# A change to a kernel

A Trainium2 kernel in raw Bass. Each change is traced through the code before it is run; then its result is given, and at the end why.

## The inputs

From the reference program:

~~~python
D_MODEL = 1024
BATCH = 1
SEQ = 1024
DEPTH = 1
CHUNK = 64
Q_BLOCK = 128
EPS = 1e-6
POOL_WIDTH = D_MODEL // 4
POOL_WINDOWS = (2, 4, 8, 16)
POOL_GROUPS = len(POOL_WINDOWS)
POOL_GROUP = POOL_WIDTH // POOL_GROUPS
GLA_WIDTH = D_MODEL // 4
GLA_HEADS = 4
GLA_HEAD_DIM = GLA_WIDTH // GLA_HEADS
GLA_GATE_RANK = 16
GLA_TAU = 16.0
FOX_WIDTH = D_MODEL - POOL_WIDTH - GLA_WIDTH
FOX_HEAD_DIM = 64
FOX_HEADS = FOX_WIDTH // FOX_HEAD_DIM
D_FF = ((-(-8 * D_MODEL // 3)) + 255) // 256 * 256
IN_SIZES = (POOL_WIDTH,
            GLA_WIDTH, GLA_WIDTH, GLA_WIDTH, GLA_WIDTH,
            GLA_GATE_RANK,
            FOX_WIDTH, FOX_WIDTH, FOX_WIDTH,
            FOX_HEADS)
IN_WIDTH = sum(IN_SIZES)
N_MIXERS = 3
PLE_DIM = 256
MLA_HEADS = 16
MLA_Q_LORA = 384
MLA_KV_LORA = 256
MLA_NOPE = 64
MLA_ROPE = 32
MLA_V = 64
MLA_WIDTH = MLA_HEADS * MLA_V
MLA_IN = MLA_Q_LORA + MLA_KV_LORA + MLA_ROPE + MLA_WIDTH
ROPE_THETA = 10000.0
CONV_WIDTH = 3
CONV_DIM = D_MODEL
def setup_inputs(seed=0):
    out = dict(first_inputs(seed))
    for name, value in second_inputs(seed + 1).items():
        if name != "x":
            out[name + "_2"] = value
    return out
def setup_inputs(seed=0):
    import zlib
    import numpy as np
    out = dict(_drawn_inputs(seed))
    spreads = {}
    factors = {'ln1': 3.611,
     'b_a': 4.171,
     'gla_gn': 8.0,
     'ln2': 4.472,
     'ln_f': 2.897,
     'norm_g_2': 8.0,
     'mla_q_norm_2': 8.0,
     'mla_kv_norm_2': 8.0,
     'p_2': 4.55,
     'ple_proj_2': 4.549,
     'ple_gate_2': 8.0}
    for name, (base, spread) in spreads.items():
        noise = np.random.default_rng([zlib.crc32(name.encode()), seed]).standard_normal(out[name].shape)
        drawn = base * np.exp(spread * noise) if base else spread * noise
        out[name] = __import__('jax').numpy.asarray(drawn.astype(out[name].dtype))
    for name, factor in factors.items():
        out[name] = (out[name] * factor).astype(out[name].dtype)
    return out
~~~

## The kernel

This version passes the check below. Parts that the changes do not touch are left out, as marked.

~~~python
from contextlib import ExitStack
import numpy as np
import concourse.bass as bass
from concourse import mybir
F32 = mybir.dt.float32
F32R = mybir.dt.float32r
BF16 = mybir.dt.bfloat16
U32 = mybir.dt.uint32
I32 = mybir.dt.int32
ALU = mybir.AluOpType
ACT = mybir.ActivationFunctionType
LN_EXP = "natural_log_exp_and_others"
AX_X = mybir.AxisListType.X
P = 128
# ... lines 15 to 24 left out
FOX_H = 8
HD = 64
# ... lines 27 to 41 left out
U_REST = U_FQK + FOX_H
assert len(U_FV) == FOX_H // 2
# ... lines 44 to 69 left out
def build(nc, wpack, xT, pT, vecs, consts, pos, outT, f_rows):
    with ExitStack() as ctx:
        def sem(name):
            return ctx.enter_context(nc.semaphore(name))
# ... lines 74 to 117 left out
        PS = ctx.enter_context(nc.psum_tensor("ps", [P, 8, HALF], F32))
# ... lines 119 to 151 left out
        def project(pe, slot, kts, hi, lo, dst, done=True, halves=(0, 1)):
# ... lines 153 to 177 left out
        def project_by_half(pe, units, hi, lo, arrived, together):
            def part(u, dst, half, kt):
# ... lines 180 to 186 left out
            for half in range(2):
                if together[half]:
                    for kt in range(DT):
                        arrived(half, kt)
                        for u, dst in units:
                            part(u, dst, half, kt)
                else:
                    for i, (u, dst) in enumerate(units):
                        for kt in range(DT):
                            if i == 0:
                                arrived(half, kt)
                            part(u, dst, half, kt)
        def norm_sum_pe(pe, s, n_ssq, src, col=0):
            s.wait(pe, "ssq", n_ssq)
            for b in range(DT):
                last = nc.tensor.matmul(PS[:, 7, col + b:col + b + 1], src[:, b * P:(b + 1) * P], ones[:, 0:1],
                                        start=True, stop=True)
            return last
        def norm_spread_pe(pe, s, src, bank):
            s.wait(pe, "diag", 1)
            for half in range(2):
                last = nc.tensor.matmul(PS[:, bank + half, :], ones[:, :], src[:, half * HALF:(half + 1) * HALF],
# ... lines 209 to 213 left out
        def norm_root(act, s, width, col=0):
            s.wait(act, "ms", 1)
            nc.scalar.activation(rt[:, 0:DT], PS[:, 7, col:col + DT], ACT.Sqrt, bias=eps, scale=1.0 / width)\
# ... lines 217 to 229 left out
        def norm_scaled(s, dst, src, gain):
            if gain is None:
                return nc.vector.tensor_tensor(dst, src, flat(PS[:, 4:6, :]), ALU.mult)
            return nc.vector.scalar_tensor_tensor(dst, src, gain, flat(PS[:, 4:6, :]), ALU.mult, ALU.mult)
        def norm_split_dve(dve, s, n, src, gain, hi, lo):
            for k in range(n + 1):
                if k < n:
                    if k >= 2:
                        s.wait(dve, "lo", k - 1)
                    norm_scaled(s, tmp[k % 2][:, :], src(k), gain(k)).then_inc(s["h"], 1)
                if k >= 1:
                    s.wait(dve, "hi", k)
                    nc.vector.tensor_tensor(lo(k - 1), tmp[(k - 1) % 2][:, :], hi(k - 1).bitcast(F32), ALU.subtract)\
                        .then_inc(s["lo"], 1)
        def norm_split_act(act, s, tiles, hi):
            for k in tiles:
                s.wait(act, "h", k + 1)
                nc.scalar.activation(hi(k), tmp[k % 2][:, :], ACT.Copy).then_inc(s["hi"], 1)
# ... lines 248 to 259 left out
        def half_root(act, s, half):
            s.wait(act, "ms", half + 1)
            nc.scalar.activation(rt[:, half * 4:half * 4 + 4], PS[:, 7, half * 4:half * 4 + 4], ACT.Sqrt, bias=eps, scale=1.0 / D)\
# ... lines 263 to 270 left out
        def half_split_dve(dve, s, half, k, gain):
# ... lines 272 to 277 left out
            if k >= 1:
                s.wait(dve, "hi", half * DT + k)
                nc.vector.tensor_tensor(h_lo[:, k - 1, c], tmp[(k - 1) % 2][:, c], h_hi[:, k - 1, c].bitcast(F32), ALU.subtract)\
                    .then_inc(s["lo"], 1)
        def half_split_act(act, s, half, k):
            s.wait(act, "h", half * DT + k + 1)
            nc.scalar.activation(h_hi[:, k, cols(half)], tmp[k % 2][:, cols(half)], ACT.Copy).then_inc(s["hi"], 1)
# ... lines 285 to 306 left out
        def halved_dve(dve, first, added, s, after, residual=None, sums=((ssq, sq),)):
            def add(i, c, src, u, n, j):
                if residual is not None:
                    return residual(i, c, n, j)
                dve.wait_ge(unit_done, u + 3)
                tile = flat(x[:, bass.ds(i, 1), c])
                nc.vector.tensor_tensor(tile, src, tile, ALU.add).then_inc(added, 1)
            def total(c, n):
                for i, (whole, part) in enumerate(sums):
# ... lines 316 to 318 left out
                    nc.vector.tensor_tensor(whole[:, c], whole[:, c], part[:, c], ALU.add).then_inc(s["ssq"], 1)
            for whole, _ in sums:
                nc.vector.memset(whole[:, :], 0.0).then_inc(s["ssq"], 1)
            for i, src in enumerate((pjA, pjB)):
                add(i, slice(0, T), flat(src), first + i, i, i)
# ... lines 324 to 332 left out
        def halved_act(act, added, added0, s, after, gate=None):
            def square(i, c, src, j, n):
                if gate is not None:
                    gate(src, c, j, n)
                act.wait_ge(added, n + (added0 + 1))
                nc.scalar.activation(sq[:, c], flat(x[:, bass.ds(i, 1), c]), ACT.Square).then_inc(s["sq"], 1)
            for i, src in enumerate((pjA, pjB)):
                square(i, slice(0, T), flat(src), i, i)
# ... lines 341 to 392 left out
        def residual_dve(dve, first, added, added0, s=None, ssq_first=True):
            if s is not None:
                nc.vector.memset(ssq[:, :], 0.0).then_inc(s["ssq"], 1)
            with dve.Fori(0, DT // 2) as it:
                for j, src in enumerate((pjA, pjB)):
                    tile = flat(x[:, bass.ds(it * 2 + j, 1), :])
                    dve.wait_ge(unit_done, it * 2 + (first + j + 3))
                    nc.vector.tensor_tensor(tile, flat(src), tile, ALU.add).then_inc(added, 1)
                    if s is not None:
# ... lines 402 to 404 left out
        def residual_squares(act, added, added0, s):
            with act.Fori(0, DT // 2) as it:
                for j in range(2):
                    act.wait_ge(added, it * 2 + (added0 + j + 3))
                    nc.scalar.activation(sq[:, :], flat(x[:, bass.ds(it * 2 + j, 1), :]), ACT.Square).then_inc(s["sq"], 1)
        class Attention:
            def __init__(self, k, heads, rows_max, rows, mask):
                self.k, self.heads, self.rows_max, self.rows, self.mask = k, heads, rows_max, rows, mask
                self.s_ready = sem(f"{k}_s_ready")
                self.exp_done = sem(f"{k}_exp_done")
                self.p_hi_done = sem(f"{k}_p_hi_done")
                self.p_lo_done = sem(f"{k}_p_lo_done")
                self.pv_hi = sem(f"{k}_pv_hi")
                self.pv_done = sem(f"{k}_pv_done")
                self.vt_ready = sem(f"{k}_vt_ready")
                self.vT_done = sem(f"{k}_vT_done")
                self.vaug_done = sem(f"{k}_vaug_done")
                self.mp_ready = sem(f"{k}_mp_ready")
                self.max_done = sem(f"{k}_max_done")
                self.mT_ready = sem(f"{k}_mT_ready")
                self.cneg_done = sem(f"{k}_cneg_done")
                self.hi_done = sem(f"{k}_hi_done")
                self.lo_done = sem(f"{k}_lo_done")
                self.rope_done = sem(f"{k}_rope_done")
                self.ln_done = sem(f"{k}_ln_done")
                self.r0_done = sem(f"{k}_r0_done")
                self.newton = sem(f"{k}_newton")
                self.norm_done = sem(f"{k}_norm_done")
                self.mx_done = sem(f"{k}_mx_done")
                self.setup = sem(f"{k}_setup")
                self.row_in = [sem(f"{k}_row_in{b}") for b in range(2)]
        PIECES = []
        for half in range(2):
            for j in range(4 * (half + 1)):
                d = j * P - half * HALF
                PIECES.append((half, j, min(max(d, 0), 256), d))
        N_PIECES = len(PIECES)
        LAST_OF_HALF = (3, N_PIECES - 1)
        S_BANK, O_BANK = (4, 5), (6, 7)
        MAX_BANK = ((0, 0), (1, 0), (2, 0), (3, 0), (2, 4), (0, 2), (2, 5), (0, 6))
        MAX_AFTER = {4: (0, 1), 5: (2, 3), 6: (4,), 7: (5,), 8: (6,), 9: (7,)}
        N_MAX = len(MAX_BANK)
        V_BANK, M_BANK = 2, 3
        Pt = [at(f"probs{s}", R_W + 8192 + 2048 * s, [P, HALF]) for s in range(4)]
        P_lo = [at(f"probs_lo{s}", R_W + 8192 + 2048 * s, [P, HALF], F32R) for s in range(4)]
        ln_sum = at("ln_sum", R_W, [P, HALF])
        r0 = at("r0", R_W + 2048, [P, HALF])
        newton = at("newton", R_W + 4096, [P, HALF])
        rec = at("rec", R_W + 6144, [P, HALF])
        def max_width(i):
            w = max(256, (i % 4 + 1) * P)
            return w, i // 4 * HALF + w
        def buffers(k, q_at, klo_at, vaug_at, vlo_at, phi_at):
            q_hi = [at(f"{k}_q_hi{b}", q_at + 4096 * b, [P, T], F32R) for b in range(2)]
            q_lo = [at(f"{k}_q_lo{b}", q_at + 8192 + 4096 * b, [P, T], F32R) for b in range(2)]
            k_hi = [at(f"{k}_k_hi{b}", q_at + 16384 + 4096 * b, [P, T], F32R) for b in range(2)]
            k_lo = [at(f"{k}_k_lo{b}", klo_at + 4096 * b, [P, T], F32R) for b in range(2)]
            vaug = [at(f"{k}_vaug{b}", vaug_at + 4096 * b, [P, DT, P], F32R) for b in range(2)]
            v_lo = [at(f"{k}_v_lo{b}", vlo_at + 2048 * b, [P, DT, HD], F32R) for b in range(2)]
            p_hi = [at(f"{k}_p_hi{s}", phi_at + 2048 * s, [P, HALF], F32R) for s in range(2)]
            return (q_hi, q_lo, k_hi, k_lo, vaug), v_lo, p_hi
        def score_pe(pe, A, n, b, g):
            q_hi, q_lo, k_hi, k_lo, vaug = A.bufs
            half, j, off, d = PIECES[g]
            bank = S_BANK[g % 2]
            out = PS[:, bank, 0:HALF - off]
            t = slice(half * HALF + off, (half + 1) * HALF)
# ... lines 472 to 479 stand in the diff
                m = masks[:, A.mask + 1, P - extra:2 * P]
                last = nc.tensor.matmul(PS[:, bank, 0:P + extra], ident_bf[:, :], m, start=False, stop=True)
            last.then_inc(A.s_ready, 1)
        def value_pe(pe, A, n, b, g):
            half, j, off, d = PIECES[g]
            if j == 0 and not (isinstance(n, int) and n == 0):
                pe.wait_ge(A.norm_done, n * 2 + (half - 1))
            pe.wait_ge(A.p_hi_done, n * N_PIECES + (g + 1))
            p = A.p_hi[g % 2][:, 0:HALF - off]
            nc.tensor.matmul(PS[:, O_BANK[half], off:HALF], A.bufs[4][b][:, j, :], p, start=(j == 0), stop=False)
            nc.tensor.matmul(PS[0:HD, O_BANK[half], off:HALF], A.v_lo[b][:, j, :], p, start=False, stop=False).then_inc(A.pv_hi, 1)
        def value_low_pe(pe, A, n, b, g):
            half, j, off, d = PIECES[g]
            pe.wait_ge(A.p_lo_done, n * N_PIECES + (g + 3))
            nc.tensor.matmul(PS[:, O_BANK[half], off:HALF], A.bufs[4][b][:, j, :], P_lo[g % 4][:, 0:HALF - off],
                             start=False, stop=(g in LAST_OF_HALF)).then_inc(A.pv_done, 1)
        def vtrans_pe(pe, A, n, src):
            pe.wait_ge(A.vT_done, n + 1)
            pe.wait_ge(A.max_done, n * N_MAX + 7)
            for j in range(DT):
                dst, part = PS[:, V_BANK, j * HD:(j + 1) * HD], src[0:HD, j * P:(j + 1) * P]
                if j == 0:
                    nc.tensor.matmul(dst, part, ident[0:HD, 0:HD], start=True, stop=True)
                else:
                    last = nc.tensor.transpose(dst, part, ident[0:HD, 0:HD])
            last.then_inc(A.vt_ready, 1)
        def max_pe(pe, A, n, b, i):
            q_hi, _, k_hi, _, _ = A.bufs
            r = slice(0, A.rows_max)
            bank, reduced = MAX_BANK[i]
            if reduced:
                pe.wait_ge(A.max_done, n * N_MAX + reduced)
            queries = q_hi[b][r, i * P:(i + 1) * P]
            if i >= 4:
                nc.tensor.matmul(PS[:, bank, :], queries, k_hi[b][r, 0:HALF], start=True, stop=True)
            w, c, d = max_width(i)[0], i // 4, i % 4 * P
            nc.tensor.matmul(PS[:, bank + c, 0:w], queries, k_hi[b][r, c * HALF:c * HALF + w], start=True, stop=False)
            nc.tensor.matmul(PS[:, bank + c, d:w], ident_bf[:, :], masks[:, A.mask, 0:w - d], start=False, stop=True)\
                .then_inc(A.mp_ready, 1)
        def max_row_pe(pe, A, n):
            pe.wait_ge(A.mx_done, n + 1)
            nc.tensor.transpose(PS[0:DT, M_BANK, 0:P], mx[:, 0:DT], ident[:, :]).then_inc(A.mT_ready, 1)
        def exp_act(act, A, n, g):
            half, j, off, d = PIECES[g]
            scores = PS[:, S_BANK[g % 2], 0:HALF - off]
# ... lines 525 to 530 left out
        def low_pool(pool, A, n, g):
            off = PIECES[g][2]
            w = slice(0, HALF - off)
            pool.wait_ge(A.exp_done, n * N_PIECES + (g + 1))
            nc.gpsimd.tensor_tensor(P_lo[g % 4][:, w], Pt[g % 4][:, w], A.p_hi[g % 2][:, w].bitcast(F32), ALU.subtract)\
                .then_inc(A.p_lo_done, 1)
        def rough_act(act, A, n, half):
            act.wait_ge(A.pv_done, n * N_PIECES + (LAST_OF_HALF[half] + 1 + 4))
            if half == 1 or not (isinstance(n, int) and n == 0):
                act.wait_ge(A.norm_done, n * 2 + half)
            nc.scalar.activation(ln_sum[0:HD, :], PS[HD:P, O_BANK[half], :], ACT.Ln).then_inc(A.ln_done, 1)
            act.wait_ge(A.ln_done, n * 2 + (half + 1))
            nc.scalar.activation(r0[0:HD, :], ln_sum[0:HD, :], ACT.Exp, scale=-1.0).then_inc(A.r0_done, 1)
        def norm_half_dve(dve, A, n, b, half, tile, gate):
            dve.wait_ge(A.r0_done, n * 2 + (half + 1))
            steps = 3 if gate else 2
            seq = n * (2 * steps) + half * steps
            rows = slice(HD * b, HD * b + HD)
            if half == 1 or not (isinstance(n, int) and n == 0):
                dve.wait_ge(A.newton, seq)
                dve.wait_ge(A.norm_done, n * 2 + half)
            nc.vector.tensor_tensor(newton[0:HD, :], PS[HD:P, O_BANK[half], :], r0[0:HD, :], ALU.mult).then_inc(A.newton, 1)
            dve.wait_ge(A.newton, seq + 1)
            nc.vector.scalar_tensor_tensor(rec[rows, :], newton[0:HD, :], -2.0, r0[0:HD, :], ALU.add, ALU.mult).then_inc(A.newton, 1)
            dve.wait_ge(A.newton, seq + 2)
            dst = flat(mix[rows, bass.ds(tile, 1), half * HALF:(half + 1) * HALF])
            if gate:
                nc.vector.tensor_tensor(rec[rows, :], rec[rows, :], dst, ALU.mult).then_inc(A.newton, 1)
                dve.wait_ge(A.newton, seq + 3)
            nc.vector.scalar_tensor_tensor(dst, PS[0:HD, O_BANK[half], :], -1.0, rec[rows, :], ALU.mult, ALU.mult).then_inc(A.norm_done, 1)
        def max_dve(dve, A, n, i):
            dve.wait_ge(A.mp_ready, n * N_MAX + (i + 1))
            bank = MAX_BANK[i][0]
            nc.vector.reduce_max(mx[:, i:i + 1], flat(PS[:, bank:bank + 2, :])[:, 0:max_width(i)[1]] if i >= 4 else
                                 PS[:, bank, 0:max_width(i)[1]], AX_X).then_inc(A.max_done, 1)
        def negate_dve(dve, A, n):
            dve.wait_ge(A.max_done, (n + 1) * N_MAX)
            nc.vector.tensor_scalar(mx[:, 0:8], mx[:, 0:8], -1.0, None, ALU.mult).then_inc(A.mx_done, 1)
        def vaug_dve(dve, A, n, b):
            dve.wait_ge(A.vt_ready, n + 1)
            v = PS[:, V_BANK, :].rearrange("p (j e) -> p j e", e=HD)
            nc.vector.tensor_copy(A.bufs[4][b][:, :, 0:HD], v).then_inc(A.vaug_done, 1)
            dve.wait_ge(A.vaug_done, n * 2 + 1)
            nc.vector.tensor_tensor(A.v_lo[b][:, :, :], v, A.bufs[4][b][:, :, 0:HD].bitcast(F32), ALU.subtract).then_inc(A.vaug_done, 1)
        def max_row_dve(dve, A, n):
            dve.wait_ge(A.mT_ready, n + 1)
            nc.vector.tensor_copy(c_neg[:, :], PS[0:DT, M_BANK, 0:P]).then_inc(A.cneg_done, 1)
# ... lines 578 to 586 stand in the diff
        mla_vT = at("mla_vT", R_W + 16384, [HD, T])
        def attend_pe(pe, A, n, b, after=()):
            for g in range(N_PIECES):
                value_pe(pe, A, n, b, g)
                if g:
                    value_low_pe(pe, A, n, b, g - 1)
                if g + 2 < N_PIECES:
                    pe.wait_ge(A.exp_done, n * N_PIECES + (g + 1))
                    score_pe(pe, A, n, b, g + 2)
                if after and g < N_PIECES - 1:
                    after(g)
            value_low_pe(pe, A, n, b, N_PIECES - 1)
            if after:
                after(N_PIECES - 1)
        def step_pe(pe, A, n, b, turn, project_head, vT):
            prev = None if isinstance(n, int) and n == 0 else n - 1
            def first_scores():
                if isinstance(n, int) and n == 1 and A is mla:
                    pe.wait_ge(mla_constants, 8)
                if prev is not None:
                    pe.wait_ge(A.row_in[1 - b], 16 * turn if b == 0 else turn * 16 + 16)
                    score_pe(pe, A, prev, 1 - b, 0)
                    score_pe(pe, A, prev, 1 - b, 1)
            def maxima(g):
# ... lines 611 to 617 stand in the diff
                    if i == 2:
                        pe.wait_ge(A.vT_done, n + 1)
                    max_pe(pe, A, n, b, i)
                if g == N_PIECES - 1:
                    vtrans_pe(pe, A, n, vT)
                    max_row_pe(pe, A, n)
            project_head(pe, n, b, first_scores)
            if prev is not None:
                attend_pe(pe, A, prev, 1 - b, maxima)
            else:
                for g in range(N_PIECES):
                    maxima(g)
        def last_pe(pe, A):
            pe.wait_ge(A.row_in[1], 16 * (A.heads // 2))
            for g in range(2):
                score_pe(pe, A, A.heads - 1, 1, g)
            attend_pe(pe, A, A.heads - 1, 1)
        def step_act(act, A, n, b, turn, prepare):
            prev = None if isinstance(n, int) and n == 0 else n - 1
            todo = prepare(act, n, b, turn)
            for g in range(N_PIECES):
                if prev is not None:
                    exp_act(act, A, prev, g)
                if g in todo:
                    todo[g]()
                if g == 6 and prev is not None:
                    rough_act(act, A, prev, 0)
            if prev is not None:
                rough_act(act, A, prev, 1)
            max_row_act(act, A, n, b, turn)
        def last_act(act, A, split=None):
            for g in range(N_PIECES):
                exp_act(act, A, A.heads - 1, g)
                if g == 6:
                    rough_act(act, A, A.heads - 1, 0)
                if split is not None and g >= N_PIECES - 2:
                    act.wait_ge(A.norm_done, 2 * (A.heads - 2))
                    split(g - (N_PIECES - 2))
            rough_act(act, A, A.heads - 1, 1)
            if split is not None:
                for k in range(2, DT - 1):
                    split(k)
        def step_dve(dve, A, n, b, turn, prepare, tile0, gate):
            prev = None if isinstance(n, int) and n == 0 else n - 1
            prepare(dve, n, b)
            tile = turn + (tile0 - (b == 0))
            for i in range(N_MAX):
                max_dve(dve, A, n, i)
                if i == 3 and prev is not None:
# ... lines 667 to 670 left out
            if prev is not None:
                norm_half_dve(dve, A, prev, 1 - b, 1, tile, gate)
        def steps(eng, A, step):
            for b in range(2):
                step(b, b, 0)
            with eng.Fori(1, A.heads // 2) as turn:
                for b in range(2):
                    step(turn * 2 + b, b, turn)
# ... lines 679 to 683 left out
        FR = slice(32, 32 + FOX_H)
# ... lines 685 to 719 left out
        def small_dve(dve):
# ... lines 721 to 725 left out
            dve.wait_ge(f_log, 3)
            dve.wait_ge(f_y, 2)
            nc.vector.tensor_tensor(f_t[0][FR, :], f_t[2][FR, :], f_t[0][FR, :], ALU.subtract).then_inc(f_sum, 1)
            dve.wait_ge(f_sum, 1)
            nc.vector.tensor_tensor_scan(f_t[1][FR, :], f_one[FR, :], f_t[0][FR, :], 0.0, ALU.mult, ALU.add).then_inc(f_sum, 1)
            dve.wait_ge(f_sum, 2)
            nc.vector.tensor_copy(f_hi[FR, :], f_t[1][FR, :]).then_inc(f_sum, 1)
            dve.wait_ge(f_sum, 3)
            nc.vector.tensor_tensor(f_lo[FR, :], f_t[1][FR, :], f_hi[FR, :].bitcast(F32), ALU.subtract).then_inc(f_sum, 1)
        def small_act(act):
            act.wait_ge(unit_done, U_SMALL + 3)
            bf = vec[FR, V_BF:V_BF + 1]
            act.wait_ge(f_y, 1)
            nc.scalar.activation(f_t[1][FR, :], flat(pjA)[FR, :], ACT.Abs, bias=bf).then_inc(f_log, 1)
            act.wait_ge(f_log, 1)
            nc.scalar.activation(f_t[2][FR, :], f_t[1][FR, :], ACT.Exp, scale=-1.0).then_inc(f_log, 1)
            act.wait_ge(f_log, 2)
            nc.scalar.activation(f_t[2][FR, :], f_t[2][FR, :], ACT.Ln, bias=one[FR, :]).then_inc(f_log, 1)
            act.wait_ge(f_sum, 4)
            act.dma_start(f_rows[0, :, :], f_hi[FR, :].bitcast(F32)).then_inc(f_stored, 16)
            act.dma_start(f_rows[1, :, :], f_lo[FR, :].bitcast(F32)).then_inc(f_stored, 16)
        one = small_const[:, K_EPS - K_CNT + 1:K_EPS - K_CNT + 2]
        def fox_values_pe(pe):
            pe.wait_ge(w_split, U_FV[1] + 3)
            project(pe, U_FV[1] % 2, range(DT), h_hi, h_lo, FV_BANKS[1])
        FV_BANKS = (pjB, PS[:, 4:6, :], pjB, PS[:, 6:8, :])
        def fox_values_act(act, i):
            act.wait_ge(unit_done, U_FV[i] + 3)
            nc.scalar.activation(mix[:, i, :], flat(FV_BANKS[i]), ACT.Copy).then_inc(fv_read, 1)
        def fox_project(pe, n, b, first_scores):
            if isinstance(n, int) and n == 0:
                pe.wait_ge(f_y, 1)
                pe.wait_ge(f_log, 1)
                pe.wait_ge(w_split, U_FQK0 + 3)
                project(pe, U_FQK0 % 2, range(DT), h_hi, h_lo, pjA)
                for i in range(2, FOX_H // 2):
                    pe.wait_ge(w_split, U_FV[i] + 3)
                    if i == 2:
                        pe.wait_ge(fv_read, 1)
                    project(pe, U_FV[i] % 2, range(DT), h_hi, h_lo, FV_BANKS[i])
                return
            pe.wait_ge(w_split, n + (U_FQK + 3))
            project(pe, (U_FQK + b) % 2, range(DT), h_hi, h_lo, pjA, done=False, halves=(0,))
            first_scores()
            project(pe, (U_FQK + b) % 2, range(DT), h_hi, h_lo, pjA, halves=(1,))
        def fox_prepare_act(act, n, b, turn):
# ... lines 772 to 804 stand in the diff
            pool.wait_ge(rope_s, ROPE_STEPS)
            q_hi, q_lo, k_hi, k_lo, vaug = fox.bufs
# ... lines 807 to 815 stand in the diff
        MIX_ORDER = (4, 5, 6, 7, 0, 1, 2, 3)
        def mix_hi_act(k, hi_done):
            nc.scalar.activation(hi_tile(k), mix[:, k, :], ACT.Copy).then_inc(hi_done, 1)
        def mix_lo_dve(dve, k, i, hi_done, lo_done):
            dve.wait_ge(hi_done, i + 1)
            nc.vector.tensor_tensor(mix_lo[:, k, :], mix[:, k, :], hi_tile(k).bitcast(F32), ALU.subtract).then_inc(lo_done, 1)
        def pool_dve(dve):
            dve.wait_ge(rest_read, 2)
            count = [0]
            def shifted(dst, src, w):
                nc.vector.tensor_copy(dst[:, :, 0:w], src[:, :, 0:w])
                nc.vector.tensor_tensor(dst[:, :, w:T], src[:, :, w:T], src[:, :, 0:T - w], ALU.add).then_inc(pool_step, 1)
                count[0] += 1
                dve.wait_ge(pool_step, count[0])
            u = z8[:, 0:2, :]
            shifted(s2, u, 1)
            shifted(s4, s2, 2)
            s8_ = s8[:, :].rearrange("p (a n) -> p a n", a=1)
            shifted(s8_, s4[:, 1:2, :], 4)
            shifted(s2[:, 1:2, :], s8_, 8)
            cnt = small_const[:, 0:32].rearrange("p (c n) -> p c n", c=2)
            for c, r, src, w in ((0, 0, s2[:, 0, :], 2), (0, HD, s4[:, 0, :], 4), (1, 0, s8[:, :], 8), (1, HD, s2[:, 1, :], 16)):
                rows = slice(r, r + HD)
                nc.vector.tensor_tensor(src[rows, 0:16], src[rows, 0:16], cnt[rows, c, :], ALU.mult).then_inc(pool_step, 1)
                count[0] += 1
                nc.vector.scalar_tensor_tensor(z8[rows, c, 16:T], src[rows, 16:T], 1.0 / w, z8[rows, c, 16:T],
                                               ALU.mult, ALU.subtract)
                dve.wait_ge(pool_step, count[0])
                last = nc.vector.tensor_tensor(z8[rows, c, 0:16], src[rows, 0:16], z8[rows, c, 0:16], ALU.subtract)
            last.then_inc(pool_d, 1)
        def pool_pe(pe):
            pe.wait_ge(pool_d, 1)
            pe.wait_ge(g_act, 2)
            for c in range(2):
                for half in range(2):
                    last = nc.tensor.matmul(PS[:, 4 + 2 * c + half, :], vec[:, V_WPOOL + P * c:V_WPOOL + P * c + P],
                                            z8[:, c, half * HALF:(half + 1) * HALF], start=True, stop=True)
            last.then_inc(pool_mm, 1)
        def pool_act(act):
            act.wait_ge(pool_mm, 1)
            for c in range(2):
                nc.scalar.activation(mix[:, c, :], psflat(4 + 2 * c, 2), ACT.Copy, scale=vec[:, V_PS + c:V_PS + c + 1]).then_inc(pool_out, 1)
        def by_chunk(ap):
            return ap.rearrange("p c (n t) -> p (c n) t", t=CHUNK)
        def chunk_col(col):
            return by_chunk(bcum[:, :, :])[:, :, col:col + 1].to_broadcast([P, 2 * NCH, CHUNK])
# ... lines 862 to 879 left out
        def rest_pe(pe):
            for i in range(N_REST):
# ... lines 882 to 885 left out
                if i == 0:
                    pe.wait_ge(small_read, 1)
                    pe.wait_ge(fox.norm_done, 2 * FOX_H)
# ... lines 889 to 939 left out
        def rest_act(act):
# ... lines 941 to 945 left out
            nc.scalar.activation(tau(g1), tau(g1), ACT.Exp, scale=-1.0).then_inc(g_act, 1)
# ... lines 947 to 949 left out
            def store(i, fn=ACT.Copy):
# ... lines 951 to 957 left out
            nc.scalar.activation(tau(e_q), tau(g1), ACT.Exp, scale=inv).then_inc(g_act, 1)
            act.wait_ge(g_act, 5)
            nc.scalar.activation(tau(g1), tau(g1), ACT.Exp, scale=-inv).then_inc(g_act, 1)
            nc.scalar.activation(tau(g0), tau(bcum), ACT.Exp, scale=inv).then_inc(g_act, 1)
            nc.scalar.activation(dec[:, :], by_chunk(bcum[:, :, :])[:, :, CHUNK - 1], ACT.Exp, scale=inv).then_inc(g_act, 1)
# ... lines 963 to 967 left out
            nc.scalar.activation(tau(g0), tau(g0), ACT.Exp, scale=inv).then_inc(g_act, 1)
# ... lines 969 to 972 left out
            nc.scalar.activation(kd_tok[:, :, :, :].rearrange("p a c n -> p (a c n)"), psflat(4, 4), ACT.Copy).then_inc(g_ktok, 1)
            store(8, ACT.Silu)
            act.wait_ge(g_vt, 1)
            nc.scalar.activation(v_tok[:, :, :, :].rearrange("p a c n -> p (a c n)"), psflat(4, 4), ACT.Copy).then_inc(g_vtok, 1)
            store(9, ACT.Silu)
        def gla_act(act):
# ... lines 979 to 982 left out
            nc.scalar.activation(tau(gla_o), psflat(4, 4), ACT.Copy).then_inc(g_o1, 1)
# ... lines 984 to 988 left out
            for c in range(2):
# ... lines 990 to 992 left out
                nc.scalar.activation(gla_y[:, c, :], gla_ln[:, c, :], ACT.Exp, scale=-0.5).then_inc(g_act, 1)
# ... lines 994 to 996 left out
        def gla_dve(dve):
# ... lines 998 to 1005 left out
            nc.vector.tensor_tensor(tau(g0), tau(g0), tau(g1), ALU.subtract).then_inc(g_dve, 1)
# ... lines 1007 to 1010 left out
            nc.vector.tensor_tensor(by_chunk(g1[:, :, :]), by_chunk(bcum[:, :, :]), chunk_col(CHUNK // 2 - 1), ALU.subtract).then_inc(g_dve, 1)
# ... lines 1012 to 1020 left out
            nc.vector.tensor_tensor(by_chunk(g0[:, :, :]), chunk_col(CHUNK - 1), by_chunk(bcum[:, :, :]), ALU.subtract).then_inc(g_dve, 1)
# ... lines 1022 to 1066 left out
            for c, src in enumerate((pjA, pjB)):
                dve.wait_ge(g_inter, c + 1)
                nc.vector.tensor_tensor(gla_o[:, c, :], flat(src), gla_o[:, c, :], ALU.add).then_inc(g_o, 1)
# ... lines 1070 to 1119 left out
        def mlp_act(act):
            for c, fc in enumerate(MLP_CHUNKS):
                with act.Fori(0, fc) as f:
# ... lines 1123 to 1126 left out
                    nc.scalar.activation(flat(a_hi[:, bass.ds(f, 1), :]), tmp[1][:, :], ACT.Copy).then_inc(a_split_hi, 1)
                if c == len(MLP_CHUNKS) - 1:
                    two_norms_act(act)
        def mlp_dve(dve):
            for c, fc in enumerate(MLP_CHUNKS):
                with dve.Fori(0, fc) as f:
# ... lines 1133 to 1137 left out
                    nc.vector.tensor_tensor(flat(a_lo[:, bass.ds(f, 1), :]), tmp[1][:, :],
                                            flat(a_hi[:, bass.ds(f, 1), :]).bitcast(F32), ALU.subtract).then_inc(a_split_lo, 1)
# ... lines 1140 to 1160 left out
        def two_norms_act(act):
            def squares(i, c, n):
                act.wait_ge(dn_added, LAST0 + n + 1)
                nc.scalar.activation(sq[:, c], x[:, i, c], ACT.Square).then_inc(N3["sq"], 1)
                nc.scalar.activation(sq2[:, c], x[:, i, c], ACT.Square, scale=vec[:, V_LNF + i:V_LNF + i + 1]).then_inc(N3["sq"], 1)
            def roots(half):
                c = slice(half * 4, half * 4 + 4)
                N3.wait(act, "ms", half + 1)
                nc.scalar.activation(rt[:, c], PS[:, 7, c], ACT.Sqrt, bias=eps, scale=1.0 / D).then_inc(N3["rt"], 1)
                N3.wait(act, "rv", 5 * half + 3)
                nc.scalar.activation(rt[:, DT + half * 4:DT + half * 4 + 4], rv[:, DT + half * 4:DT + half * 4 + 4], ACT.Sqrt,
                                     bias=eps, scale=1.0 / D).then_inc(N3["rt"], 1)
# ... lines 1173 to 1268 left out
        def mla_in_dve(dve):
# ... lines 1270 to 1297 left out
            for s, n, k0, hi, lo in ((NQ, 3, 0, cq_hi, cq_lo), (NKV, 2, 3, ckv_hi, ckv_lo)):
                s.wait(dve, "h", n)
                for k in range(n):
                    s.wait(dve, "hi", k + 1)
                    nc.vector.tensor_tensor(lo[:, k, :], u5[:, k0 + k, :], hi[:, k, :].bitcast(F32), ALU.subtract).then_inc(s["lo"], 1)
        def mla_in_act(act):
# ... lines 1304 to 1320 left out
            for s, n, k0, hi in ((NQ, 3, 0, cq_hi), (NKV, 2, 3, ckv_hi)):
                s.wait(act, "h", n)
                for k in range(n):
                    nc.scalar.activation(hi[:, k, :], u5[:, k0 + k, :], ACT.Copy).then_inc(s["hi"], 1)
# ... lines 1325 to 1349 left out
        def mla_setup_act(act):
            act.wait_ge(kr_step, 3)
            for b in range(2):
                nc.scalar.activation(mla.bufs[2][b][CR, :], k_rope[CR, :], ACT.Copy).then_inc(mla.setup, 1)
        def mla_setup_dve(dve):
            NKV.wait(dve, "lo", 2)
            dve.wait_ge(mla.setup, 2)
            for b in range(2):
                nc.vector.tensor_tensor(mla.bufs[3][b][CR, :], k_rope[CR, :], mla.bufs[2][b][CR, :].bitcast(F32), ALU.subtract)\
                    .then_inc(mla.setup, 1)
        def mla_constants_pool(pool):
            pool.wait_ge(unit_done, U_Z + DT + 2)
            NKV.wait(pool, "lo", 2)
            q_hi, q_lo, k_hi, k_lo, vaug = mla.bufs
            pool.wait_ge(w_split, U_HEAD + 1 + 2)
            n = 0
            for b in range(2):
                for dst, value in ((q_lo[b][96:97, :], 0.0), (k_hi[b][96:97, :], 1.0), (k_lo[b][96:97, :], 0.0), (vaug[b][:, :, HD:P], 1.0)):
                    nc.gpsimd.memset(dst.bitcast(F32), value).then_inc(mla_constants, 1)
# ... lines 1369 to 1371 left out
        def mla_prepare_act(act, n, b, turn):
            q_hi, q_lo, k_hi, k_lo, vaug = mla.bufs
            q, kv = flat(pjA), flat(pjB)
            act.wait_ge(q_ready, n + 1)
            nc.scalar.activation(q_hi[b][0:HD, :], q[0:HD, :], ACT.Copy, scale=MLA_SCALE).then_inc(mla.hi_done, 1)
            def keys():
                act.wait_ge(unit_done, n + (U_HEAD + 3))
                nc.scalar.activation(k_hi[b][0:HD, :], kv[0:HD, :], ACT.Copy).then_inc(mla.hi_done, 1)
            def values():
                if not (isinstance(n, int) and n == 0):
                    act.wait_ge(mla.vt_ready, n)
                nc.scalar.activation(mla_vT[:, :], kv[HD:P, :], ACT.Copy).then_inc(mla.vT_done, 1)
            def rope():
                act.wait_ge(mla.rope_done, n * 3 + 3)
                nc.scalar.activation(q_hi[b][CR, :], rope_x[CR, :], ACT.Copy).then_inc(mla.hi_done, 1)
            return {1: keys, 3: rope, 4: values}
        def mla_prepare_dve(dve, n, b):
            q_hi, q_lo, k_hi, k_lo, vaug = mla.bufs
# ... lines 1390 to 1397 left out
            dve.wait_ge(mla.hi_done, n * 3 + 1)
            nc.vector.scalar_tensor_tensor(q_lo[b][0:HD, :], q[0:HD, :], MLA_SCALE, q_hi[b][0:HD, :].bitcast(F32),
                                           ALU.mult, ALU.subtract).then_inc(mla.lo_done, 1)
            dve.wait_ge(mla.hi_done, n * 3 + 2)
            nc.vector.tensor_tensor(k_lo[b][0:HD, :], kv[0:HD, :], k_hi[b][0:HD, :].bitcast(F32), ALU.subtract).then_inc(mla.lo_done, 1)
            dve.wait_ge(mla.hi_done, n * 3 + 3)
            dve.wait_ge(mla.rope_done, n * 3 + 3)
            nc.vector.tensor_tensor(q_lo[b][CR, :], rope_x[CR, :], q_hi[b][CR, :].bitcast(F32), ALU.subtract).then_inc(mla.lo_done, 1)
# ... lines 1406 to 1442 left out
        def emb_act(act):
            for e in range(DT):
                act.wait_ge(unit_done if e % 4 == 3 else pp_ready, U_PLE + e // 4 + 3 if e % 4 == 3 else e - e // 4 + 1)
                nc.scalar.activation(emb[:, e, :], flat((pjA, pjB)[e % 2]), ACT.Copy).then_inc(pp_read, 1)
# ... lines 1447 to 1450 left out
        def ple_act(act):
            def gate(src, c, j, n):
                act.wait_ge(unit_done, n + (U_GATE + 3))
                act.wait_ge(ple_added, n + 1)
                nc.scalar.activation(tmp[j][:, c], src, ACT.Sigmoid).then_inc(pg_read, 1)
            halved_act(act, ple_added, 2, N5, {0: lambda: half_root(act, N5, 0)}, gate)
            half_root(act, N5, 1)
        def ple_dve(dve):
            dve.wait_ge(N4["lo"], N4.base["lo"] + DT)
            def gated(i, c, n, j):
                tile, product = flat(x[:, bass.ds(i, 1), c]), tmp[j][:, c]
                dve.wait_ge(pg_read, n + 1)
                nc.vector.tensor_tensor(product, flat(emb[:, bass.ds(i, 1), c]), product, ALU.mult).then_inc(ple_mul, 1)
                dve.wait_ge(ple_mul, n + 1)
                nc.vector.tensor_tensor(tile, product, tile, ALU.add).then_inc(ple_added, 1)
            def scale(half, tiles):
# ... lines 1467 to 1469 left out
            def after1():
                N5.wait(dve, "bc", 1)
                scale(0, range(3))
            halved_dve(dve, U_GATE, ple_added, N5, {0: lambda: half_diag(dve, N5, 0), 1: after1, 2: lambda: scale(0, range(3, 6)),
                                                    3: lambda: scale(0, range(6, DT))}, gated)
            half_diag(dve, N5, 1)
            N5.wait(dve, "bc", 2)
            scale(1, range(DT))
# ... lines 1478 to 1488 left out
        def rope_dve(dve):
# ... lines 1490 to 1498 left out
            steps = [lambda: nc.vector.tensor_copy(a, pos_i[r, :]),
                     lambda: nc.vector.tensor_scalar(a, a, freq, None, ALU.mult),
                     lambda: nc.vector.tensor_scalar(turns, a, float(1 / two_pi), magic, ALU.mult, ALU.add),
                     lambda: nc.vector.tensor_scalar(turns, turns, magic, None, ALU.subtract),
# ... lines 1503 to 1519 left out
        def rope_act(act):
            act.wait_ge(rope_s, 8)
            nc.scalar.activation(ang[2][CR, :], ang[0][CR, :], ACT.Sin, scale=0.5).then_inc(rope_a, 1)
# ... lines 1523 to 1525 left out
        def first_total_dve(dve, half, k):
# ... lines 1527 to 1529 left out
            part = first_sq[k % 2]
            if k == 0:
                nc.vector.tensor_copy(ssq[:, c], part[:, c]).then_inc(N1["ssq"], 1)
            else:
                N1.wait(dve, "ssq", i)
                nc.vector.tensor_tensor(ssq[:, c], ssq[:, c], part[:, c], ALU.add).then_inc(N1["ssq"], 1)
# ... lines 1536 to 1578 left out
        def _(sp):
# ... lines 1580 to 1583 left out
            def load(u, s):
                sp.wait_ge(w_split, u + 1)
                sp.dma_start(raw[s][:, :, :].rearrange("p k n -> p (k n)"), wpack[u, :, :] if isinstance(u, int) else
                             wpack[bass.ds(u, 1), :, :].rearrange("o p n -> (o p) n")).then_inc(w_loaded[s], 16)
# ... lines 1588 to 1600 left out
        def _(pool):
# ... lines 1602 to 1605 left out
            def split(u, s, loads, kts=slice(0, DT)):
# ... lines 1607 to 1610 left out
                nc.gpsimd.tensor_tensor(w_lo[s][:, kts, :], raw[s][:, kts, :], w_hi[s][:, kts, :].bitcast(F32), ALU.subtract)\
# ... lines 1612 to 1619 left out
            def heads(A, first):
                def step(n, b, turn):
                    u = first + b + 1
                    split(turn * 2 + u, u % 2, turn * 16 + (u // 2 * 16 + 16))
# ... lines 1624 to 1631 left out
            heads(fox, U_FQK)
            units(U_FQK + FOX_H + 1, U_DN[-1])
# ... lines 1634 to 1639 left out
        def _(act):
            act.sem_inc(fox.pv_done, 4)
            act.sem_inc(fox.pv_hi, 2)
            act.sem_inc(fox.p_lo_done, 2)
# ... lines 1644 to 1657 left out
            steps(act, fox, lambda n, b, turn: step_act(act, fox, n, b, turn, fox_prepare_act))
            last_act(act, fox)
# ... lines 1660 to 1666 left out
            steps(act, mla, lambda n, b, turn: step_act(act, mla, n, b, turn, mla_prepare_act))
# ... lines 1668 to 1672 left out
            nc.scalar.activation(tau(p_hi), tau(p_raw), ACT.Copy).then_inc(p_hi_done, 1)
# ... lines 1674 to 1678 left out
        def _(dve):
# ... lines 1680 to 1687 left out
            steps(dve, fox, lambda n, b, turn: step_dve(dve, fox, n, b, turn, fox_prepare_dve, 4, False))
            for half in range(2):
                norm_half_dve(dve, fox, FOX_H - 1, 1, half, 4 + FOX_H // 2 - 1, False)
# ... lines 1691 to 1696 left out
            steps(dve, mla, lambda n, b, turn: step_dve(dve, mla, n, b, turn, mla_prepare_dve, 0, True))
# ... lines 1698 to 1705 left out
            nc.vector.tensor_tensor(tau(p_lo), tau(p_raw), tau(p_hi).bitcast(F32), ALU.subtract).then_inc(p_lo_done, 1)
# ... lines 1707 to 1711 left out
        def _(pe):
# ... lines 1713 to 1716 left out
            steps(pe, fox, lambda n, b, turn: step_pe(pe, fox, n, b, turn, fox_project, fox_vT))
            last_pe(pe, fox)
# ... lines 1719 to 1732 left out
            steps(pe, mla, lambda n, b, turn: step_pe(pe, mla, n, b, turn, mla_project, mla_vT))
# ... lines 1734 to 1739 left out
def shape_constants():
# ... lines 1741 to 1754 left out
    for tile, row, w in ((0, 0, 2), (0, HD, 4), (1, 0, 8), (1, HD, 16)):
        c[row:row + HD, K_CNT + 16 * tile:K_CNT + 16 * tile + 16] = 1.0 / np.minimum(t + 1, w)
# ... lines 1757 to 1764 left out
def pack_units(w_in, w_o, w_gu, w_down, mla_in, w_q_b, w_kv_b, mla_out, ple_gate, ple_proj):
    units = np.zeros((N_UNITS, P, DT, P), np.float32)
    def put(u, w, cols, kt0=0, to=0, rows=slice(None)):
        part = w[rows][:, cols]
        k = part.shape[0] // P
        units[u, :, kt0:kt0 + k, to:to + part.shape[1]] = part.reshape(k, P, -1).transpose(1, 0, 2)
# ... lines 1771 to 1773 left out
    put(U_SMALL, w_in, tile(C_FF, FOX_H), to=32)
    for i in range(FOX_H // 2):
        put(U_FV[i], w_in, tile(C_FV + P * i))
    for h in range(FOX_H):
# ... lines 1778 to 1811 left out
def pack_vectors(inputs):
# ... lines 1813 to 1817 left out
    v[32:32 + FOX_H, V_BF] = np.asarray(inputs["b_f"])[0]
# ... lines 1819 to 1824 left out
def kernel(**inputs):
# ... lines 1826 to 1842 left out
    f_rows = nc.dram_tensor("f_rows", (2, FOX_H, T), F32).ap()
    build(nc, *args, out, f_rows)
    r = run_bass_kernel_spmd(nc, [{f"in_{n}": a for n, a in arrays.items()}], core_ids=[0])
    return np.ascontiguousarray(r.results[0]["out"].T).reshape(1, T, D)
~~~

## The check

Each version is built for the chip and then run in the instruction-level simulator with its race detector on. The run must end, and the outputs must be finite and agree with the reference within bounds. A version can fail by a data race, a semaphore race, a deadlock, NaN or inf, wrong values, a read of memory that it has not written, or a refusal by the build. The simulator fills memory that was never written with NaN and refuses most reads of bytes that still belong to an earlier tile. The race detector takes semaphore waits and drains, with what follows from them, as order. Queue order serves between TensorE's matmuls and transposes, except in the row-tile case below; on another engine it does not order a compute instruction's write after an earlier compute instruction's read, whatever the distance. It also counts as data races, when nothing orders them, two engines on one PSUM bank and 32-partition quadrant, reads included; two matmuls from different row tiles of one tiling mode into one bank and quadrant; and two Pool instructions in which different Q7 cores both read or both write the same 16 partitions, the cores being counted from each operand's start partition. A wait on an engine's compute instruction covers its earlier compute instructions. Most reads of SBUF or PSUM bytes last written under another tensor's name are refused, padding included.

## Change 1, to the kernel above

~~~diff
--- before.py
+++ after.py
@@ -472,8 +472,11 @@
             r = slice(0, A.rows)
             keys = slice(j * P, (j + 1) * P)
             masked = d >= 0
-            nc.tensor.matmul(out, k_lo[b][r, keys], q_hi[b][r, t], start=True, stop=False)
-            nc.tensor.matmul(out, k_hi[b][r, keys], q_lo[b][r, t], start=False, stop=False)
+            if A is fox:
+                nc.tensor.matmul(out, k_lo[b][:, keys], q_lo[b][:, t], start=True, stop=False)
+            else:
+                nc.tensor.matmul(out, k_lo[b][r, keys], q_hi[b][r, t], start=True, stop=False)
+                nc.tensor.matmul(out, k_hi[b][r, keys], q_lo[b][r, t], start=False, stop=False)
             last = nc.tensor.matmul(out, k_hi[b][r, keys], q_hi[b][r, t], start=False, stop=not masked)
             if masked:
                 extra = d - off
@@ -578,9 +581,10 @@
         def max_row_act(act, A, n, b, turn):
             act.wait_ge(A.cneg_done, n + 1)
             act.dma_start(A.bufs[0][b][A.rows - 1:A.rows, :].bitcast(F32), c_neg[:, :].bitcast(F32)).then_inc(A.row_in[b], 16)
-        fox = Attention("fox", FOX_H, HD + 1, HD + 2, 0)
+        fox = Attention("fox", FOX_H, HD + 2, HD + 3, 0)
         fox.bufs, fox.v_lo, fox.p_hi = buffers("fox", R_X, R_X + 24576, R_S + 8192, R_S + 20480, R_S + 24576)
         fox.f_in = [sem(f"fox_f_in{b}") for b in range(2)]
+        fox.copied = sem("fox_copied")
         fox_vT = at("fox_vT", R_S + 16384, [HD, T])
         mla = Attention("mla", MLA_H, NOPE + ROPE, NOPE + ROPE + 1, 2)
         mla.bufs, mla.v_lo, mla.p_hi = buffers("mla", R_H + 40960, R_S + 8192, R_S + 16384, R_S + 24576, R_S + 4096)
@@ -611,7 +615,8 @@
                 if g == min(MAX_AFTER):
                     pe.wait_ge(A.lo_done, (n + 1) * A.n_lo)
                     if A is fox:
-                        pe.wait_ge(A.f_in[b], turn * 32 + 32)
+                        pe.wait_ge(A.copied, (n + 1) * 2)
+                        pe.wait_ge(A.f_in[b], turn * 16 + 16)
                     elif prev is None:
                         pe.wait_ge(A.setup, 4)
                 for i in MAX_AFTER.get(g, ()):
@@ -772,33 +777,38 @@
             q_hi, q_lo, k_hi, k_lo, vaug = fox.bufs
             src = flat(pjA)
             if isinstance(n, int) and n == 0:
-                act.wait_ge(fox.setup, 10)
+                act.wait_ge(fox.setup, 6)
                 act.wait_ge(f_stored, 32)
             else:
                 act.wait_ge(fox.vt_ready, n)
-            for part, row in ((0, k_hi[b]), (1, k_lo[b])):
-                act.dma_start(row[HD:HD + 1, :].bitcast(F32), f_rows[part, bass.ds(n, 1), :]).then_inc(fox.f_in[b], 16)
+            act.dma_start(k_hi[b][HD:HD + 2, :].bitcast(F32), f_rows[:, bass.ds(n, 1), :].rearrange("a o t -> (a o) t")).then_inc(fox.f_in[b], 16)
             def queries():
                 act.wait_ge(unit_done, U_FQK0 + 3 if isinstance(n, int) and n == 0 else n + (U_FQK + 3))
-                nc.scalar.activation(q_hi[b][0:HD, :], src[0:HD, :], ACT.Copy, scale=HD ** -0.5).then_inc(fox.hi_done, 1)
+                nc.scalar.activation(q_lo[b][0:HD, :], src[0:HD, :], ACT.Copy, scale=HD ** -0.5).then_inc(fox.hi_done, 1)
+            def queries_again():
+                act.wait_ge(fox.hi_done, n * 2 + 1)
+                nc.scalar.activation(q_hi[b][0:HD, :], q_lo[b][0:HD, :].bitcast(F32), ACT.Copy).then_inc(fox.copied, 1)
+            def keys_again():
+                act.wait_ge(fox.hi_done, n * 2 + 2)
+                nc.scalar.activation(k_hi[b][0:HD, :], k_lo[b][HD:P, :].bitcast(F32), ACT.Copy).then_inc(fox.copied, 1)
             def values():
                 if isinstance(n, int) and n == 0:
                     for i in range(2, FOX_H // 2):
                         fox_values_act(act, i)
                 nc.scalar.activation(fox_vT[:, :], flat(mix[HD * b:HD * b + HD, bass.ds(turn, 1), :]), ACT.Copy).then_inc(fox.vT_done, 1)
-            return {1: queries, 3: values}
+            return {1: queries, 2: queries_again, 3: keys_again, 4: values}
         def fox_prepare_dve(dve, n, b):
             q_hi, q_lo, k_hi, k_lo, vaug = fox.bufs
             src = flat(pjA)
             dve.wait_ge(unit_done, U_FQK0 + 3 if isinstance(n, int) and n == 0 else n + (U_FQK + 3))
             if isinstance(n, int) and n == 0:
-                dve.wait_ge(fox.setup, 10)
+                dve.wait_ge(fox.setup, 6)
             dve.wait_ge(fox.hi_done, n * 2 + 1)
-            nc.vector.tensor_copy(k_hi[b][0:HD, :], src[HD:P, :]).then_inc(fox.hi_done, 1)
-            nc.vector.scalar_tensor_tensor(q_lo[b][0:HD, :], src[0:HD, :], HD ** -0.5, q_hi[b][0:HD, :].bitcast(F32),
+            nc.vector.tensor_copy(k_lo[b][HD:P, :], src[HD:P, :]).then_inc(fox.hi_done, 1)
+            nc.vector.scalar_tensor_tensor(q_lo[b][HD:P, :], src[0:HD, :], HD ** -0.5, q_lo[b][0:HD, :].bitcast(F32),
                                            ALU.mult, ALU.subtract).then_inc(fox.lo_done, 1)
             dve.wait_ge(fox.hi_done, n * 2 + 2)
-            nc.vector.tensor_tensor(k_lo[b][0:HD, :], src[HD:P, :], k_hi[b][0:HD, :].bitcast(F32), ALU.subtract)\
+            nc.vector.tensor_tensor(k_lo[b][0:HD, :], src[HD:P, :], k_lo[b][HD:P, :].bitcast(F32), ALU.subtract)\
                 .then_inc(fox.lo_done, 1)
         def fox_constants_pool(pool):
             pool.wait_ge(f_stored, 32)
@@ -807,9 +817,8 @@
             pool.wait_ge(w_split, U_FQK + 1 + 2)
             n = 0
             for b in range(2):
-                for dst, value in ((q_hi[b][HD:HD + 2, :], 1.0), (q_lo[b][HD:HD + 2, :], 0.0), (k_hi[b][HD:HD + 2, :], 1.0),
-                                   (k_lo[b][HD:HD + 2, :], 0.0), (vaug[b][:, :, HD:P], 1.0)):
-                    nc.gpsimd.memset(dst.bitcast(F32), value).then_inc(fox.setup, 1)
+                for dst in (q_hi[b][HD:HD + 3, :], k_hi[b][HD:HD + 3, :], vaug[b][:, :, HD:P]):
+                    nc.gpsimd.memset(dst.bitcast(F32), 1.0).then_inc(fox.setup, 1)
                     n += 1
                     pool.wait_ge(fox.setup, n)
         fox.n_lo = 2
~~~

### Trace

1. The hunks, in order.
- `score_pe`: for fox, two 66-row low matmuls become one 128-row matmul of `k_lo[b][:, keys]` with `q_lo[b][:, t]`; banks 4 and 5 as before.
- `Attention("fox", ...)`: `rows_max` 65 to 66, `rows` 66 to 67; new semaphore `fox.copied`.
- `step_pe`: a wait on `copied`; the `f_in` target goes from 32 to 16 per turn.
- Act prepare: one DMA of two rows into `k_hi` rows 64 and 65; queries go to `q_lo[0:64]`; two new copies fill `q_hi[0:64]` and `k_hi[0:64]`; values move from g=3 to g=4; the setup count becomes 6.
- DVE prepare: high keys to `k_lo[64:128]`, query remainder to `q_lo[64:128]`, key remainder to `k_lo[0:64]`.
- Pool constants: three memsets per buffer, rows 64 to 66 of `q_hi` and `k_hi`, plus the `vaug` ones.

2. Is the algebra the same? `k_lo` holds [remainder; high key] and `q_lo` holds [high query; remainder]. The 128-row product is k_lo·q_hi + k_hi·q_lo, the two removed products. The forget row's low part was k_lo row 64 times 1; it is now k_hi row 65 times the q_hi one. Row 66 is 1 in `k_hi` and the negated maximum in `q_hi`, since `A.bufs[0][b][A.rows - 1:A.rows, :]` is row 66. The 67-row matmul therefore adds f_hi + f_lo − max. The maximum uses rows 0..65, including f_lo, and never the old maximum in row 66. Values agree.

3. Is every byte written before it is read, now that the `k_lo` and `q_lo` memsets are gone? `k_lo` gets 64:128 from `tensor_copy` and 0:64 from the subtraction; `q_lo` gets 0:64 from Act and 64:128 from `scalar_tensor_tensor`. All are T wide and under the right names. `q_hi` and `k_hi` have 0:64 from the copies and 64:67 from Pool, then the DMAs. No row above 66 of the high tiles is read. Every byte is covered.

4. Does the memory's earlier occupant race with partitions 66 to 127? Pool waits `f_stored` and `rope_s` at `ROPE_STEPS` before its memsets, and both Act and DVE wait `fox.setup` 6, which all six memsets reach (3 × 2). `q_lo` and `k_lo` were already written over their full width in rows 0:66 behind such waits. An occupant confined to rows above 65 would have to be in left-out lines; nothing printed shows one.

5. Counts. Head n is turn·2+b. `f_in[b]` gains 16 per turn: heads 0, 2, 6 reach 16, 32, 64, matching `turn * 16 + 16` at turns 0, 1, 3. Only one DMA per semaphore is in flight, because the next waits `vt_ready`, after PE's `f_in` wait. `copied` is 2 after head 0, 10 after head 4, 16 after head 7, as PE asks. `hi_done`: Act makes 2n+1; DVE waits it and makes 2n+2; Act's `keys_again` waits 2n+2 before the next head's increment. `lo_done` stays at two per head. No count can be met by a different increment.

6. Does PE read before Act's copies land? The first reader is `max_pe` at g=4, after `lo_done`, `copied` and `f_in`. `copied` covers Act's earlier `q_lo[0:64]` write as well; `lo_done` covers DVE's `k_lo[64:128]` copy. Scores come one step later, after `row_in`. Closed for raw reads.

7. Write after read on buffer reuse, head n against n−2. Act waits `vt_ready` n. That increment ends step n−1 on PE, after `attend_pe` of head n−2 and after all its scores. PE had also waited `lo_done` and `copied` of head n−2, so DVE's read of `q_lo[0:64]` and Act's reads of `q_lo` and `k_lo` are finished. DVE's writes follow `hi_done` 2n+1, which Act increments after that wait. So Act's own write of `q_lo` after its own earlier read is ordered through PE. The two-row DMA into `k_hi` sits behind the same wait.

8. Same-engine data on one head. `queries_again` waits `hi_done` 2n+1 before reading what `queries` wrote. DVE waits 2n+2 before reading `k_lo[64:128]`. The query remainder depends on Act's write, under wait 2n+1. Each dependent pair has its semaphore: the Trainium skill's Vector page says the DRAIN after every DVE op does not make a same-engine read-after-write safe.

9. Can two engines meet on a PSUM bank? Act reads pjA in `queries`; DVE starts only after that increment. The two added Act copies read SBUF. PE overwrites the banks at g=4 after `lo_done`. For n=0, values read pjB and banks 6, 7 at g=4; max i=2 waits `vT_done` 1 at g=5, which comes after those reads. Nothing overlaps.

10. Does the move make a deadlock? On PE for n≥1, unit n is projected before `attend_pe`, so `queries` at g=1 can run. Act passes exp 2 and 3 with scores issued at attend g=0 and 1, then `keys_again` needs only DVE. DVE is at the head of its step, needing `unit_done` and `hi_done`. PE stops first at after(4), needing `copied`, which Act gives after exp 3. Values follow exp 4; PE wants `vT_done` at after(5), which itself needs exp 5, issued after values. For n=0 there is no exp, and PE has projected U_FV 2 and 3 before `maxima`. No cycle.

11. Are the operands legal? DVE's `scalar_tensor_tensor` has one PSUM input at 0, one SBUF input at 0 and output at 64; the last subtraction has inputs at 64 and 64, output at 0. With one SBUF tensor each, the two-SBUF-input quadrant hang does not apply, and neither has two PSUM inputs. Act copies 64 partitions from 64 to 0, as `mla_vT` already does. Memsets of 3 partitions start at 64, and each is followed by a wait, so Pool instructions do not overlap. All matmul operands start at partition 0. The high operands come from writes into F32R tiles; copying an already rounded value keeps it exact.

12. Is the row DMA right? `f_rows[:, bass.ds(n, 1), :]` is [2, 1, T]; merging `a` with a size-1 `o` leaves step 8·T, count 2. The destination's two partitions are dim 0 with a contiguous row. Could the merge be refused because steps 8192 and 1024 are not nested? The count of `o` is 1, so a single step expresses it; a refusal would be builder behaviour not visible here. The order is part 0 to row 64 and part 1 to row 65, after `f_stored` 32.

13. Weighing. The algebra, counts, reuse order and bank order hold. The riskiest new access is Act overwriting `q_lo[b][0:64]`, which DVE, Act and PE read for head n−2; `act.wait_ge(fox.vt_ready, n)`, with PE's waits on `lo_done` and `copied` before it, closes it. The size-1 merge and unseen occupants of the upper partitions remain as small doubts. The forecast is a pass.

Verdict before the run: it passes the check (chance of passing: 86 in 100).

### Result

The version passed the check. It also gave the right result on a Trainium2 chip.

## Why change 1 passed

A near version failed with a data race:

~~~text
PsumBankConflict: PSUM bank conflict (core 0): DVE READ(ps) and the earlier Activation READ(ps) both use PSUM bank 0, partitions 64-95, and nothing orders them: the earlier instruction is Activation instruction #55 and engine DVE is only synchronized with Activation instructions through #53.
Prior Instruction I-914 : ACT Activation out=[dt.float32r@fox_k_hi0_95_set:[[1024, 64], [1, 1024]]] in=[dt.float32@ps_set+262144:[[4096, 64], [1, 1024]], 0, 1, 0] func=ActivationFunctionType.Copy  update:S[fox_copied]++1
[cut]
~~~

From that version to this one:

~~~diff
--- before.py
+++ after.py
@@ -787,7 +787,9 @@
                 nc.scalar.activation(q_lo[b][0:HD, :], src[0:HD, :], ACT.Copy, scale=HD ** -0.5).then_inc(fox.hi_done, 1)
             def queries_again():
-                nc.scalar.activation(q_hi[b][0:HD, :], src[0:HD, :], ACT.Copy, scale=HD ** -0.5).then_inc(fox.copied, 1)
+                act.wait_ge(fox.hi_done, n * 2 + 1)
+                nc.scalar.activation(q_hi[b][0:HD, :], q_lo[b][0:HD, :].bitcast(F32), ACT.Copy).then_inc(fox.copied, 1)
             def keys_again():
-                nc.scalar.activation(k_hi[b][0:HD, :], src[HD:P, :], ACT.Copy).then_inc(fox.copied, 1)
+                act.wait_ge(fox.hi_done, n * 2 + 2)
+                nc.scalar.activation(k_hi[b][0:HD, :], k_lo[b][HD:P, :].bitcast(F32), ACT.Copy).then_inc(fox.copied, 1)
             def values():
                 if isinstance(n, int) and n == 0:
~~~

The most fragile place is the head projection in PSUM, `src = flat(pjA)`, which Act and DVE both read. In this version Act reads it once per head, in `queries`, and DVE waits `dve.wait_ge(fox.hi_done, n * 2 + 1)`, which that read increments. The two added copies take `q_lo[b][0:HD, :]` and `k_lo[b][HD:P, :]` from SBUF, each behind its own `hi_done` wait.

The near version's `keys_again` read `src[HD:P, :]`. The message shows that Act instruction: input 64 partitions from partition 64, output `fox_k_hi0`, update `fox_copied`. DVE waits on `hi_done`, never on `copied`, so it was synchronized only through Act #53 (likely `queries`) while #55 was unordered. The DVE party is not named; likely the `tensor_copy` or the last subtraction, both of which read `src[HD:P, :]`.

The deciding rule is in the message and in the Trainium skill's PSUM page: two engines on one bank and 32-partition quadrant must be ordered, reads included. The skill reports ScalarE and VectorE reads together raising the collision on trn2. SBUF has no such rule, so DVE may read `q_lo[b][0:HD, :]` beside `queries_again`. PE overwrites bank 0 only after its `lo_done` wait, which follows DVE's reads.

The trace in hindsight. The forecast was right. Step 9 decided it: "the two added Act copies read SBUF", with DVE starting only after the increment of `queries`; steps 5 and 8 give the waits that make that SBUF source valid. Step 13 ranked the reuse of `q_lo` as riskiest, while the near version broke at the PSUM read that step 9 had closed.

Step 4 rested on left-out lines for earlier occupants of the upper partitions, step 10 on the unprinted body of `exp_act`, and step 12 on builder behaviour for the size-1 merge. The pass settles that the merge builds and that the detector found no unordered occupant; the chip gave the right result.

To carry over. When a change adds a second ScalarE copy of a PSUM tile and VectorE also reads the same bank and 32-partition quadrant, check that the two reads are ordered, as when VectorE's wait covers the added read, or that the copy takes its data from SBUF behind a wait on whoever wrote it.
